# A change to a kernel

A Trainium2 kernel in Tile. Each change is traced through the code before it is run; then its result is given, and at the end why.

## The inputs

From the reference program:

~~~python
D_MODEL = 1024
BATCH = 1
SEQ = 256
DEPTH = 2
N_META = 16
RMS_EPS = 1e-6
CONV_WIDTH = 4
SSD_HEADS = 16
SSD_HEAD_DIM = 64
SSD_WIDTH = SSD_HEADS * SSD_HEAD_DIM
SSD_GROUPS = 2
SSD_HEADS_PER_GROUP = SSD_HEADS // SSD_GROUPS
SSD_STATE = 128
SSD_CHUNK = 128
SSD_CONV_DIM = SSD_WIDTH + 2 * SSD_GROUPS * SSD_STATE
LRU_WIDTH = D_MODEL
LRU_HEADS = 16
LRU_BLOCK = LRU_WIDTH // LRU_HEADS
LRU_C = 8.0
PROJ_COLS = SSD_WIDTH + SSD_CONV_DIM + SSD_HEADS + 2 * LRU_WIDTH
MIX_WIDTH = SSD_WIDTH + LRU_WIDTH
POOL_WINDOWS = (2, 4, 8, 16)
POOL_GROUPS = len(POOL_WINDOWS)
POOL_GROUP_DIM = D_MODEL // POOL_GROUPS
POOL_MAX_WINDOW = 16
MOE_GROUPS = 4
MOE_EXPERTS_PER_GROUP = 4
MOE_EXPERTS = MOE_GROUPS * MOE_EXPERTS_PER_GROUP
MOE_TOP_K = 2
D_EXPERT = D_MODEL // 2
N_EVEN = (DEPTH + 1) // 2
N_ODD = DEPTH // 2
kernel_name = "hybrid_ssd_rglru_pool_hmoe_meta"
~~~

The reference program's inputs, by name, type and shape:

~~~text
x: float32 [1, 256, 1024]
meta_tokens: float32 [16, 1024]
norm_final: float32 [1024]
mix_norm_even: float32 [1, 1024]
w_in: float32 [1, 1024, 4624]
ssd_conv_w: float32 [1, 4, 1536]
ssd_conv_b: float32 [1, 1536]
ssd_dt_bias: float32 [1, 16]
ssd_a_log: float32 [1, 16]
ssd_d: float32 [1, 16]
ssd_norm: float32 [1, 1024]
lru_conv_w: float32 [1, 4, 1024]
lru_conv_b: float32 [1, 1024]
lru_w_a: float32 [1, 16, 64, 64]
lru_b_a: float32 [1, 1024]
lru_w_x: float32 [1, 16, 64, 64]
lru_b_x: float32 [1, 1024]
lru_lambda: float32 [1, 1024]
w_out: float32 [1, 2048, 1024]
mix_norm_odd: float32 [1, 1024]
pool_w: float32 [1, 4, 256, 256]
pool_b: float32 [1, 1024]
pool_scale: float32 [1, 1024]
ffn_norm: float32 [2, 1024]
router_group_w: float32 [2, 1024, 4]
router_group_b: float32 [2, 4]
router_expert_w: float32 [2, 1024, 16]
router_expert_b: float32 [2, 16]
expert_w_gate: float32 [2, 16, 1024, 512]
expert_w_up: float32 [2, 16, 1024, 512]
expert_w_down: float32 [2, 16, 512, 1024]
~~~

## The kernel

This version passes the check below. Parts that the changes do not touch are left out, as marked.

~~~python
from contextlib import ExitStack
import concourse.bass as bass
import concourse.tile as tile
from concourse import mybir
from concourse._compat import with_exitstack
from concourse.masks import make_identity
F32 = mybir.dt.float32
F32R = mybir.dt.float32r
I32 = mybir.dt.int32
AF = mybir.ActivationFunctionType
ALU = mybir.AluOpType
AX = mybir.AxisListType
D = 1024
KD = 8
NMETA = 16
T = 272
TOK = [(0, 16), (16, 128), (144, 128)]
NH = 16
NG = 4
NJ = 4
NE = 16
DE = 512
CAP = 64
RES0 = 3
COLD = 6060
# ... lines 26 to 31 left out
RANK = -200
SLACK = 60
EPS = 1e-6
NHS = 17
HSW = KD * T
TINY = 1.1754943508222875e-38
MARKS = None
def fr(ap):
    return ap.bitcast(F32R)
def ff(ap):
    return ap.bitcast(F32)
class Op:
    __slots__ = ("i", "prio", "eng", "fn", "dur", "func", "preds", "succs", "left", "tiles", "est", "start", "end",
                 "phase", "bytes", "what", "sig", "port")
class Program:
    FUNC_SETS = {"Exp": "e", "Tanh": "esg", "Silu": "s", "Gelu_apprx_tanh": "g", "Sqrt": "q"}
    def __init__(self, nc):
        self.nc = nc
        self.ops = []
        self.access = {}
        self.bufs = {}
        self.first = {}
        self.direct = False
        self.rank = 0
        self.phase = "start"
        self.barriers = []
        self.filler = None
    def tile(self, pool, shape, dtype, tag, bufs, name=None):
        ap = pool.tile(shape, dtype, tag=tag, name=name or tag, bufs=bufs)
        self.bufs[ap.tensor.name] = (tag, bufs)
        return ap
    def engine(self, eng, key):
        prog = self
        class Proxy:
            engine = eng
            def __getattr__(self, method):
                call = getattr(eng, method)
                def record(*a, **k):
                    if prog.direct:
                        return call(*a, **k)
                    out = k["out"] if "out" in k else a[0]
                    writes = [out] + ([k["accum_out"]] if k.get("accum_out") is not None else [])
                    skip = 0 if "out" in k else 1
                    reads = [v for v in list(a[skip:]) + [v for n, v in k.items() if n not in ("out", "accum_out")]
# ... lines 76 to 84 left out
        return Proxy()
    def region(self, ap):
        dims = [tuple(d) for d in ap.ap]
        step = dims[0][0]
        p0, f0 = divmod(ap.offset, step)
        return p0, p0 + dims[0][1], f0, f0 + sum(s * (n - 1) for s, n in dims[1:]) + 1
    @staticmethod
    def cols(ap):
        n = 1
        for _, m in list(ap.ap)[1:]:
            n *= m
        return n
    def in_psum(self, ap):
        return self.bufs.get(ap.tensor.name, ("",))[0] in ("ps", "wm")
    def cost(self, key, method, out, reads, k):
        n = self.cols(out)
        ps_ = any(self.in_psum(r) for r in reads) or self.in_psum(out)
        m = max([n] + [self.cols(r) for r in reads])
        scal = sum(isinstance(k.get(w), bass.AP) for w in ("scale", "bias", "scalar", "scalar1"))
        scal += sum(self.cols(r) == 1 for r in reads if n > 1) if not scal else 0
        if method == "dma_start":
            dims = [tuple(d) for d in (reads[0] if out.tensor.name in self.bufs else out).ap]
            row = dims[-1][1] if dims[-1][0] == 1 else 1
            total = 1
            for _, q in dims:
                total *= q
            return max(total * 4, total // row * 160) / (405.0 if row >= 512 else 358.0)
        if key == "PE":
            passes, per = (1, 1 if n >= 256 else 4) if reads[0].dtype == F32R else (2, 2)
            if method == "transpose":
                passes, per = 1, 2
            share = {64: 2, 32: 4, 16: 4}.get(out.ap[0][1], 1)
            return passes * max(n * per / 2.4 / share, self.cols(reads[0]) / 1.2) + 2
        if key == "A":
            return (51 if ps_ else 94) + m / 1.2 + 93 * (scal + (k.get("accum_out") is not None))
        if method == "memset":
            return 35 + 0.84 * m if key == "G" else 7 + 1.04 * m
        if key == "V":
            if method == "reciprocal":
                return 69 + 6.25 * m
            if method in ("tensor_scalar", "tensor_copy"):
                return 66 + (1.04 if ps_ else 0.52) * m + 61 * scal
            return 68 + 1.042 * m + 61 * scal
        if method in ("affine_select", "iota"):
            return 170 + 0.57 * m
        return 176 + m * 3.33 if method in ("tensor_scalar", "tensor_copy") else 148 + 2.1 * m
    def port(self, key, method, out, reads):
        wide = [r for r in reads if self.cols(r) > 1 and not self.in_psum(r)]
        if key == "G":
            return method in ("tensor_tensor", "tensor_scalar")
        return key == "V" and (len(wide) > 1 or (method in ("tensor_scalar", "tensor_copy") and len(wide) == 1
                                                 and not self.in_psum(out)))
    def fill(self, fn):
        op = Op()
        op.i, op.eng, op.fn, op.phase = -1, None, fn, "fill"
        self.filler = op
    def add(self, key, fn, reads, writes, dur, func=None):
# ... lines 142 to 146 left out
        op.bytes = 0
        op.port = False
        op.sig = getattr(self, "sig", None)
        if MARKS is not None:
# ... lines 151 to 154 left out
            op.what = "%s:%d" % (f.f_code.co_name, f.f_lineno)
        for ap, w in [(r, False) for r in reads] + [(x, True) for x in writes]:
            name = ap.tensor.name
            if name not in self.bufs:
                continue
            psum = self.bufs[name][0] in ("ps", "wm")
            reg = (0, 128, 0, 1 << 30) if psum else self.region(ap)
            seen = self.access.setdefault(name, [])
            keep = []
# ... lines 164 to 172 left out
            if name not in op.tiles:
                op.tiles.append(name)
            self.first.setdefault(name, op.i)
        self.ops.append(op)
        return op
    def barrier(self, fn):
        op = Op()
        op.i, op.eng, op.fn, op.dur, op.func = len(self.ops), None, fn, 0, None
        op.prio, op.preds, op.succs, op.tiles, op.phase, op.bytes = op.i, set(), [], [], self.phase, 0
        self.ops.append(op)
        self.barriers.append(op)
    LAT = {"PE": 230, "A": 120, "V": 120, "G": 120, "SP": 1000}
    def order(self, spare=99, slack=SLACK):
        ops = self.ops
        uses = {}
        for op in ops:
# ... lines 189 to 192 left out
            for t in op.tiles:
                uses[t] = uses.get(t, 0) + 1
        ends = {t: 0 for t in uses}
        by_tag = {}
        for t in sorted(uses, key=lambda t: self.first[t]):
            by_tag.setdefault(self.bufs[t][0], []).append(t)
        free = {}
# ... lines 200 to 213 left out
        last = 0
# ... lines 215 to 219 left out
        def admit(op):
            if op.eng == "SP":
                return
            if op.i > limit:
                parked.append(op)
            else:
                ready[op.eng].append(op)
# ... lines 227 to 347 left out
    def issue(self):
        self.direct = True
        names = []
        for op in self.order():
            r = op.fn()
            if MARKS is not None and r is not None and hasattr(r, "ins"):
                MARKS.append((r.ins.name, op))
# ... lines 355 to 364 left out
):
    nc = tc.nc
    prog = Program(nc)
    V, A, G, PE, SP = (prog.engine(e, k) for e, k in (
        (nc.vector, "V"), (nc.scalar, "A"), (nc.gpsimd, "G"), (nc.tensor, "PE"), (nc.sync, "SP")))
    const = ctx.enter_context(tc.tile_pool(name="const", bufs=1))
    hsp = ctx.enter_context(tc.tile_pool(name="hsp", bufs=NHS))
    bp = ctx.enter_context(tc.tile_pool(name="bp", bufs=1))
    psp = ctx.enter_context(tc.tile_pool(name="psp", bufs=7, space=bass.MemoryType.PSUM))
    def ps(name):
        return prog.tile(psp, [128, 512], F32, "ps", 7, name)
    def one(name, shape, dt=F32):
        return prog.tile(const, shape, dt, name, 1, name)
    def b4(name):
        return prog.tile(bp, [128, 1024], F32, "b4", 7, name)
    def b2(name):
        return prog.tile(bp, [128, 512], F32, "b2", 4, name)
    def b1(name):
        return prog.tile(bp, [128, T], F32, "b1", 6, name)
    def mark(name):
        prog.phase = name
    def dump(name, ap):
        if dbg is not None and name in dbg:
            SP.dma_start(out=dbg[name], in_=ap)
    live = [0]
    def hs(name):
        assert live[0] < NHS, name
        live[0] += 1
        return prog.tile(hsp, [128, HSW], F32, "hs", NHS, name)
    def hs_free(n=1):
        live[0] -= n
    pieces = {}
    wq = []
    def cols_piece(src, c0, parts=1):
        def load():
            t = hs("w")
            v = t[:, : KD * 256].rearrange("p (k f) -> p k f", f=256)
            n = KD // parts
            for i in range(parts):
                SP.dma_start(
                    out=v[:, i * n:(i + 1) * n, :],
                    in_=src[i * n * 128:(i + 1) * n * 128, c0:c0 + 256].rearrange("(k p) f -> p k f", p=128),
                )
            return v
        return load
    ends = []
    def slab_end(t, n=1):
        w = t.shape[1]
        for j in range(n):
            e, k, c = len(ends) // 8, len(ends) // 4 % 2, len(ends) % 4
            dst = t[:, w - 128 * (j + 1):w - 128 * j]
            SP.dma_start(out=dst, in_=expert_w_up[0, e].rearrange("(p k) f -> p k f", k=KD)[
                :, 6 + k, c * 128:(c + 1) * 128])
            ends.append(dst)
        if len(ends) == 16:
            pieces[("u", 0, 0, 3)] = [[ends[8 * e_ + 4 * k_:8 * e_ + 4 * k_ + 4] for k_ in range(2)] for e_ in range(2)]
    def gu_piece(w, l, p, q):
        def load():
            t = hs("w")
            v = t[:, : 4 * 512].rearrange("p (e k f) -> p e k f", e=2, f=512)
            SP.dma_start(out=v, in_=w[l, 2 * p:2 * p + 2].rearrange("e (p k) f -> p e k f", k=KD)[
                :, :, 2 * q:2 * q + 2, :])
            if (l, p) == (0, 1) and len(ends) < 9:
                slab_end(t)
            return [v[:, 0], v[:, 1]]
        return load
    expert_w = dict(g=expert_w_gate, u=expert_w_up)
    def early_gu(l, kind):
        parts = []
        for e in range(2):
            v = b4("ew").rearrange("p (k f) -> p k f", f=512)
            SP.dma_start(out=v, in_=expert_w[kind][l, e].rearrange("(p k) f -> p k f", k=KD)[:, 6:8, :])
            parts.append(v)
        pieces[(kind, l, 0, 3)] = parts
    def dn_rows(p):
        return p < 7
    def dn_cols(l, p):
        c = [(256 * q, 256) for q in range(4)]
        return c[:3] + [(768, 128), (896, 128)] if (l, p) == (1, 7) else c
    def dn_row_piece(l, p, j):
        def load():
            t = hs("w")
            v = t[:, : 2 * D].rearrange("p (e f) -> p e f", e=2)
            SP.dma_start(out=v, in_=expert_w_down[l, 2 * p:2 * p + 2, (j // 2) * 256:(j // 2) * 256 + 256, :].rearrange(
                "e (p i) f -> p e i f", i=2)[:, :, j % 2, :])
            if (l, p) == (0, 0):
                slab_end(t)
            return v
        return load
    def dn_piece(l, p, c0, n):
        def load():
            t = hs("w")
            v = t[:, : 8 * n].rearrange("p (e j f) -> p e j f", e=2, f=n)
            SP.dma_start(out=v.rearrange("p e j f -> p (e j) f"),
                         in_=expert_w_down[l, 2 * p:2 * p + 2, :, c0:c0 + n].rearrange(
                             "e (j p) f -> p (e j) f", p=128))
            return v
        return load
    def gain_piece():
        t = hs("gfin")[:, 0:D]
        SP.dma_start(out=t, in_=norm_final.partition_broadcast(128))
        return t
    def pool_piece():
        t = hs("w")
        v = t[:, : 8 * 256].rearrange("p (k f) -> p k f", f=256)
        SP.dma_start(out=v, in_=pool_w[0].rearrange("g (k p) f -> p (g k) f", p=128))
        return v
# ... lines 472 to 492 left out
                    wq.append((("d", l, p, c[0]), dn_piece(l, p, *c)))
            if l == 0 and p == 6:
                wq.append((("pool",), pool_piece))
    wpos = [0]
    RES = [0]
    def pump(reserve=None, most=99):
        reserve = RES[0] if reserve is None else reserve
        while wpos[0] < len(wq) and live[0] < NHS - reserve and most > 0:
            most -= 1
            key, fn = wq[wpos[0]]
            pieces[key] = fn()
            wpos[0] += 1
    ident = one("ident", [128, 128], F32)
    identr = one("identr", [128, 128], F32R)
    ones = one("ones", [128, 128], F32)
    mle = one("mle", [128, 128], F32)
    mgt = one("mgt", [128, 128], F32)
    mgtr = one("mgtr", [16, 16], F32R)
    onesr = one("onesr", [128, 128], F32R)
    mltr = one("mltr", [128, 128], F32R)
    mlt0 = one("mlt0", [16, 128], F32R)
    quarters = one("quarters", [128, 16], F32)
    least = one("least", [128, 4, 4], F32)
    iota64 = one("iota64", [128, CAP], F32)
    first16 = one("first16", [128, 1], F32)
    prm_a = one("prm_a", [128, 108], F32)
    prm_b = one("prm_b", [128, 72], F32)
    gain_e = one("gain_e", [128, 2, KD], F32)
    dtb = one("dtb", [128, NH], F32)
    alog = one("alog", [128, NH], F32)
    dsk16 = one("dsk16", [128, NH], F32)
    dsk = one("dsk", [128, KD], F32)
    rw = one("rw", [128, 2, KD, 20], F32)
    rb = one("rb", [128, 2, 20], F32)
    hT = one("hT", [128, KD, T], F32)
    eps_t = one("eps_t", [128, 1], F32)
    def softplus(dst, v, n):
        t = b1("sp")
        av, y, s, s2, q = (t[:, i * n:i * n + n] for i in range(5))
        V.scalar_tensor_tensor(av, v, -1.0, v, op0=ALU.mult, op1=ALU.max)
        A.activation(y, av, AF.Exp, scale=-1.0)
        V.tensor_scalar(s, y, 2.0, None, op0=ALU.add)
        V.reciprocal(s, s)
        V.tensor_tensor(s, s, y, op=ALU.mult)
        V.tensor_tensor(s2, s, s, op=ALU.mult)
        V.tensor_scalar(q, s2, 1.0 / 15.0, None, op0=ALU.mult)
        for c in (13, 11, 9, 7, 5, 3):
            V.scalar_tensor_tensor(q, q, 1.0 / c, s2, op0=ALU.add, op1=ALU.mult)
        V.scalar_tensor_tensor(s, q, 1.0, s, op0=ALU.add, op1=ALU.mult)
        V.tensor_scalar(av, v, 0.0, None, op0=ALU.max)
        V.scalar_tensor_tensor(dst, s, 2.0, av, op0=ALU.mult, op1=ALU.add)
    def mixer0():
        SPLIT_IN = [(0, 4, A, V), (4, 2, A, V), (6, 2, A, G)]
        SPLIT_OUT = [(0, 4, A, V), (4, 2, A, V), (6, 2, A, G)]
        plans = {}
        NST = 26
        def split_bufs():
            return tuple(fr(b4(t)).rearrange("p (k f) -> p k f", k=4) for t in ("wh", "wl"))
        def split_part(step, parts, k0, n, eh, el):
            w = pieces[("s", step)][:, k0:k0 + n, :]
            wh, wl = (t[:, k0 % 4:k0 % 4 + n, :] for t in parts[k0 // 4])
            if eh is A:
                A.copy(wh, w)
            elif eh is not None:
                eh.tensor_scalar(wh, w, 1.0, None, op0=ALU.mult)
            if el is not None:
                return el.tensor_tensor(wl, w, ff(wh), op=ALU.subtract)
        def split_half(step, h):
            parts = plans.setdefault(step, [])
            parts.append(split_bufs())
            for k0, n, eh, el in SPLIT_IN if step < 18 else SPLIT_OUT:
                if k0 // 4 == h:
                    split_part(step, parts, k0, n, eh, el)
            if h:
                hs_free()
        def project_k(step, k, outs, xh, xl, cols=(0, 1)):
            wh, wl = plans[step][k // 4]
            for m in cols:
                ms_ = slice(m * 128, (m + 1) * 128)
                o = outs[m][:, :T]
                PE.matmul(o, wh[:, k % 4, ms_], xh[:, k, :], start=(k == 0), stop=False)
                PE.matmul(o, wh[:, k % 4, ms_], xl[:, k, :], start=False, stop=False)
                PE.matmul(o, wl[:, k % 4, ms_], xh[:, k, :], start=False, stop=(k == KD - 1))
            if k % 4 == 3 and step + 1 < NST and cols[0] == 0:
                split_half(step + 1, k // 4)
        def project(step, xh, xl):
            outs = [ps("pj"), ps("pj")]
            for cols in ((0,), (1,)) if step == NST - 1 else ((0, 1),):
                for k in range(KD):
                    project_k(step, k, outs, xh, xl, cols)
            return outs
# ... lines 584 to 590 left out
        SP.dma_start(out=pm, in_=mix_norm_even.rearrange("j (t p) -> (j t) p", p=128))
        prog.add("G", lambda: make_identity(nc, ident), [], [ident], 500)
        G.memset(ones, 1.0)
        jk = hs("jk")
# ... lines 595 to 597 left out
        pump(6, 1)
        wdt = b1("wdt")[:, :128].rearrange("p (k c) -> p k c", k=KD)
        pa = mts[:108, D:D + 128]
        pb = mts[:72, D + 128:D + 256]
        prm = []
        for dst, srcs in ((pa, (ssd_conv_w[0], ssd_conv_b, ssd_norm, lru_conv_w[0], lru_conv_b)), (None, ()),
# ... lines 604 to 610 left out
            for src in srcs:
                n = src.shape[0] * src.shape[1] // 128
                prm.append((dst[r:r + n, :], src.rearrange("j (t p) -> (j t) p", p=128)))
                r += n
        for l in range(2):
            prm.append((gain_e[:, l, :], ffn_norm[l].rearrange("(p k) -> p k", k=KD)))
            prm.append((rw[:, l, :, 0:4], router_group_w[l].rearrange("(k p) c -> p k c", p=128)))
            prm.append((rw[:, l, :, 4:20], router_expert_w[l].rearrange("(k p) c -> p k c", p=128)))
            prm.append((rb[:, l, 0:4], router_group_b[l].partition_broadcast(128)))
            prm.append((rb[:, l, 4:20], router_expert_b[l].partition_broadcast(128)))
        while prm:
            for _ in range(5):
                if prm:
                    dst, src = prm.pop(0)
                    SP.dma_start(out=dst, in_=src)
            pump(4, 1)
        mlt = b1("mlt")[:, :128]
        for t, cmp, sgn in ((mle, ALU.is_ge, 1), (mlt, ALU.is_gt, 1), (mgt, ALU.is_gt, -1)):
            G.affine_select(out=t, in_=ones, pattern=[[sgn, 128]], compare_op=cmp, fill=0.0, base=0,
                            channel_multiplier=-sgn)
        G.affine_select(out=least, in_=ones[:, 0:16].rearrange("p (a b) -> p a b", a=4),
                        pattern=[[1, 4], [-1, 4]], compare_op=ALU.is_gt, fill=0.0, base=0, channel_multiplier=0)
        G.tensor_tensor(quarters, ident[:, 0:16], ident[:, 32:48], op=ALU.add)
        for c in (64, 96):
            G.tensor_tensor(quarters, quarters, ident[:, c:c + 16], op=ALU.add)
        G.tensor_scalar(least, least, -TINY, None, op0=ALU.mult)
        G.affine_select(out=first16, in_=ones[:, 0:1], pattern=[[0, 1]], compare_op=ALU.is_gt, fill=0.0, base=16,
                        channel_multiplier=-1)
        G.tensor_scalar(identr, ident, 1.0, None, op0=ALU.mult)
        G.tensor_scalar(mgtr, mgt[:16, :16], 1.0, None, op0=ALU.mult)
        G.tensor_scalar(onesr, ones, 1.0, None, op0=ALU.mult)
        G.tensor_scalar(mltr, mlt, 1.0, None, op0=ALU.mult)
        G.memset(ff(mlt0), 0.0)
        for c in (0, 32):
            G.tensor_scalar(mlt0[:, c:c + 16], mlt[:16, 0:16], 1.0, None, op0=ALU.mult)
        G.iota(iota64, pattern=[[1, CAP]], base=1, channel_multiplier=0, allow_small_or_imprecise_dtypes=True)
        toks = [mt, xs[:, 0, :], xs[:, 1, :]]
        V.memset(eps_t, EPS)
        ss = one("ss", [128, 4], F32)
        rs = one("rs", [128, 3], F32)
        sq = one("sq0", [128, 3], F32)
        xh = one("xh0", [128, 3], F32)
        s0 = one("s0", [16, 2], F32)
        V.memset(ss, 1.0)
        A.activation(rs[:, 0:1], eps_t, AF.Sqrt)
        wb = prog.tile(psp, [128, 512], F32, "wm", 1, "wm")
        prog.fill(lambda: nc.tensor.transpose(wb[:, 0:128], ident, ident))
        A.activation(jk[:, 0:D], toks[1], AF.Square, accum_out=ss[:, 1:2])
        V.scalar_tensor_tensor(jk[:, D:D + 512], toks[2][:, 512:D], 1.0, toks[2][:, 512:D], op0=ALU.mult,
# ... lines 660 to 673 left out
        for i in (1, 2):
            for h in range(2):
                raw[i, h] = ps("raw")
                for j in range(4):
                    k = 4 * h + j
                    PE.transpose(raw[i, h][:, j * 128:(j + 1) * 128], toks[i][:, k * 128:(k + 1) * 128], ident)
        pmt = ps("pmt")
        for k in range(KD):
            PE.transpose(pmt[:, k * 16:k * 16 + 16], mt[:, k * 128:(k + 1) * 128], ident[:16, :16])
        mne = one("mne", [128, KD], F32)
        PE.transpose(pmt[:, 128:136], pm, ident[:8, :8])
        A.copy(mne, pmt[:, 128:136])
        def evac(e, i, h):
            dst = hT[:, 4 * h:4 * h + 4, 128 * i - 112:128 * i + 16]
            src = raw[i, h].rearrange("p (k t) -> p k t", k=4)
            return e.copy(dst, src) if e is A else e.tensor_copy(dst, src)
        evac(V, 1, 0)
        evac(A, 1, 1)
# ... lines 692 to 694 left out
        def normed(i, h, e):
            sl = slice(512 * h, 512 * h + 512)
            dst, src = (xm[:, sl], mt[:, sl]) if i == 0 else (xn[:, i - 1, sl], toks[i][:, sl])
            r = rs[:16, 0:1] if i == 0 else rs[:, i:i + 1]
            if e is A:
                A.activation(dst, src, AF.Copy, scale=r)
            else:
                V.tensor_scalar(dst, src, r, None, op0=ALU.mult)
# ... lines 703 to 713 left out
        def produce(k):
            b = ps("xn")
            kk = slice(k * 128, (k + 1) * 128)
            for i in (1, 2):
                PE.transpose(b[:, 128 * i - 112:128 * i + 16], xn[:, i - 1, kk], ident)
            PE.transpose(b[:, 0:16], xm[:, kk], ident[:16, :16])
            A.activation(Xh[:, k, :], b[:, :T], AF.Copy, scale=mne[:, k:k + 1])
            V.scalar_tensor_tensor(Xl[:, k, :], b[:, :T], mne[:, k:k + 1], ff(Xh[:, k, :]),
                                   op0=ALU.mult, op1=ALU.subtract)
        for k in range(KD + 2):
# ... lines 724 to 728 left out
            if k >= 2:
                project_k(0, k - 2, outs0, Xh, Xl)
        A.copy(hT[:, :, 0:16], pmt[:, 0:128].rearrange("p (k t) -> p k t", k=KD))
        hs_free()
        hs_free(3)
# ... lines 734 to 742 left out
        def conv_params():
            pt = ps("pt")
            PE.transpose(pt[:, :108], pa, ident[:108, :108])
            V.tensor_copy(prm_a, pt[:, :108])
        def params():
            pt = ps("pt")
            PE.transpose(pt[:, :72], pb, ident[:72, :72])
            V.tensor_copy(prm_b, pt[:, :72])
            V.tensor_copy(dsk[0:64, :], dsk16[0:64, 0::2])
# ... lines 752 to 760 left out
        def router_params():
            for l in range(2):
                V.tensor_tensor(rw[:, l], rw[:, l],
                                prm_b[:, 56 + 8 * l:64 + 8 * l, None].to_broadcast([128, KD, 20]), op=ALU.mult)
        st = {}
        def conv(pso, dst, w, b, t):
            A.activation(dst, pso[:, :T], AF.Identity, scale=w[:, 3, t:t + 1], bias=b[:, t:t + 1])
            for j in (1, 2, 3):
                V.scalar_tensor_tensor(dst[:, j:], pso[:, :T - j], w[:, 3 - j, t:t + 1], dst[:, j:],
                                       op0=ALU.mult, op1=ALU.add)
        silu_pend = []
        def flush_silu():
            while silu_pend:
                ap = silu_pend.pop(0)
                A.activation(ap, ap, AF.Silu)
        def post(step, outs):
            if step <= 5:
# ... lines 778 to 782 left out
            elif step <= 9:
                for m in range(2):
                    A.copy(st["z"][:, 2 * (step - 6) + m, :], outs[m][:, :T])
            elif step <= 13:
                for m in range(2):
                    t = 2 * (step - 10) + m
                    conv(outs[m], st["xb"][:, t, :], lcw, lcb, t)
            else:
                for m in range(2):
                    A.copy(st["gt"][:, 2 * (step - 14) + m, :], outs[m][:, :T])
        def act_tile(name):
            return hs(name).rearrange("p (k t) -> p k t", k=KD)
        def dt_proj():
            p = ps("dtp")
            for k2 in range(2):
                for a_ in (Xh, Xl):
                    for q in range(4):
                        k = 4 * k2 + q
                        PE.matmul(p[32 * q:32 * q + 16, :T], wdt[:, k, :], ff(a_[:, k, :]),
                                  start=(k2 == 0 and a_ is Xh), stop=(k2 == 1 and a_ is Xl))
            dtT = b1("dtT")
            G.memset(dtT, 0.0)
            for q in range(4):
                A.copy(dtT[32 * q:32 * q + 16], p[32 * q:32 * q + 16, :T])
            st["dtT"] = dtT
        dt, adt = one("dt", [128, 3, NH]), one("adt", [128, 3, NH])
        adh, adl = one("adh", [16, NH], F32R), one("adl", [16, NH], F32R)
        acs = one("acs", [128, 2, NH])
        def dt_chain():
            p = ps("dtt")
            dtr = one("dtr", [128, 3, NH])
            V.memset(dtr[:, 0, :], 0.0)
            for i, (o, sz) in enumerate(TOK):
                PE.matmul(p[:sz, i * 16:i * 16 + 16], st["dtT"][:, o:o + sz], quarters, start=True, stop=True)
                V.tensor_tensor(dtr[:sz, i, :], p[:sz, i * 16:i * 16 + 16], dtb[:sz], op=ALU.add)
            f = "p i h -> p (i h)"
            softplus(dt.rearrange(f), dtr.rearrange(f), 3 * NH)
            V.scalar_tensor_tensor(adt, dt, -1.0, aexp[:, None, :].to_broadcast([128, 3, NH]),
                                   op0=ALU.mult, op1=ALU.mult)
            V.tensor_copy(adh, adt[:16, 0, :])
            V.tensor_tensor(adl, adt[:16, 0, :], ff(adh), op=ALU.subtract)
            p = ps("acs")
            for c in (1, 2):
                PE.matmul(p[:, c * 16:c * 16 + 16], mle, adt[:, c, :], start=True, stop=True)
            V.tensor_copy(acs, p[:, 16:48].rearrange("p (c h) -> p c h", c=2))
            p = ps("acT")
            for c in (1, 2):
                PE.transpose(p[:16, (c - 1) * 128:c * 128], acs[:, c - 1, :], ident)
            ach, acl = (fr(b1(n)[:16, 0:256]) for n in ("ach", "acl"))
            st["ac"] = ach, acl
            A.copy(ach, p[:16, 0:256])
            V.tensor_tensor(acl, p[:16, 0:256], ff(ach), op=ALU.subtract)
        def tok_major_x(i):
            o, sz = TOK[i]
            dst = st["xdt"][i]
            for hf in range(2):
                p = ps("xtp")
                for t in range(4):
                    PE.transpose(p[:sz, t * 128:(t + 1) * 128], st["xT"][:, hf * 4 + t, o:o + sz], ident)
                V.tensor_tensor(
                    dst[:, hf * 512:(hf + 1) * 512].rearrange("p (h c) -> p h c", c=64),
                    p[:sz, :].rearrange("p (h c) -> p h c", c=64),
                    dt[:sz, i, hf * 8:hf * 8 + 8, None].to_broadcast([sz, 8, 64]), op=ALU.mult)
        def tok_major_b(i):
            o, sz = TOK[i]
            p = ps("btp")
            for g in range(2):
                PE.transpose(p[:sz, g * 128:(g + 1) * 128], st["BC"][:, g, o:o + sz], ident)
            A.copy(st["Bt"][:sz, i, :], p[:sz, 0:256])
        def decays():
            p = ps("dec")
            for i in range(2):
                sz = TOK[i][1]
                PE.matmul(p[:sz, i * 16:i * 16 + 16], mgt[:sz, :sz], adt[:sz, i, :], start=True, stop=True)
            PE.matmul(p[:, 32:48], ones, adt[:, 1, :], start=True, stop=True)
            dec = one("dec", [128, 3, NH])
            A.activation(dec[:16, 0, :], p[:16, 0:16], AF.Exp)
            A.activation(dec[:, 1:3, :].rearrange("p i h -> p (i h)"), p[:, 16:48], AF.Exp)
            st["dec"] = dec
        def xdd(i):
            sz = TOK[i][1]
            e = V if i == 0 else G
            e.tensor_tensor(
                st["xdd"][i].rearrange("p (h c) -> p h c", c=64),
                st["xdt"][i].rearrange("p (h c) -> p h c", c=64),
                st["dec"][:sz, i, :, None].to_broadcast([sz, 16, 64]), op=ALU.mult)
        def states():
            S1, S2 = st["S"]
            for g in range(2):
                p = ps("st0")
                PE.matmul(p, st["Bt"][:16, 0, g * 128:(g + 1) * 128], st["xdd"][0][:, g * 512:(g + 1) * 512],
                          start=True, stop=True)
                A.copy(S1[:, g * 512:(g + 1) * 512], p)
            for g in range(2):
                p = ps("st1")
# ... lines 878 to 905 left out
        def chunk0():
            r0h, r0l = (fr(b1(n)[:16, 0:256]).rearrange("p (h l) -> p h l", h=NH) for n in ("r0h", "r0l"))
            for dst, src in ((r0h, adh), (r0l, adl)):
                G.tensor_tensor(dst, mle[:16, None, :16].to_broadcast([16, NH, 16]),
                                ff(src)[:, :, None].to_broadcast([16, NH, 16]), op=ALU.mult)
            p = ps("sg0")
            f = "p h l -> p (h l)"
            PE.matmul(p[:16, :256], mgtr, r0h.rearrange(f), start=True, stop=False)
            PE.matmul(p[:16, :256], mgtr, r0l.rearrange(f), start=False, stop=True)
            m0 = b1("m0")[:16, 0:256].rearrange("p (h l) -> p h l", h=NH)
# ... lines 916 to 984 left out
        def split_act(src_hi_lo, val, k):
            hi, lo = src_hi_lo
            A.copy(hi[:, k, :], val)
            V.tensor_tensor(lo[:, k, :], val, ff(hi[:, k, :]), op=ALU.subtract)
        def group_root():
            st["rg"] = [b1("rg") for _ in range(2)]
            for g in range(2):
                A.activation(st["rg"][g], st["gs"][g][:, :T], AF.Sqrt, scale=1.0 / 512.0, bias=eps_t)
        def group_norm():
            for g in range(2):
                rg = st["rg"][g]
                V.reciprocal(rg, rg)
                for t in range(4):
                    k = 4 * g + t
                    v = st["xT"][:, k, :]
                    V.scalar_tensor_tensor(v, v, gnorm[:, k:k + 1], rg, op0=ALU.mult, op1=ALU.mult)
                    split_act(st["ys"], v, k)
        def lru_gates(t):
            xb = st["xb"][:, t, :]
            pr, pi = ps("lr"), ps("li")
            PE.matmul(pr[:, :T], st["lw"][:, 0, t, :], xb, start=True, stop=True)
            PE.matmul(pi[:, :T], st["lw"][:, 1, t, :], xb, start=True, stop=True)
            thr = st["la"][:, t, :]
            thi = b1("thi")
            A.activation(thr, pr[:, :T], AF.Tanh, scale=0.5, bias=hba[:, 0, t:t + 1])
            A.activation(thi, pi[:, :T], AF.Tanh, scale=0.5, bias=hba[:, 1, t:t + 1])
            A.activation(st["lq"][:, t, :], thr, AF.Tanh, scale=sp2[:, t:t + 1], bias=sp2[:, t:t + 1])
            A.activation(thr, thr, AF.Exp, scale=sp4n[:, t:t + 1], bias=sp4n[:, t:t + 1])
            V.scalar_tensor_tensor(xb, thi, 1.0, xb, op0=ALU.add, op1=ALU.mult)
        def lru_sqrt(t0, t1):
            A.activation(st["lq"][:, t0:t1, :], st["lq"][:, t0:t1, :], AF.Sqrt, scale=0.25)
        def lru_scan(t):
            a, q, w = st["la"][:, t, :], st["lq"][:, t, :], st["xb"][:, t, :]
            V.scalar_tensor_tensor(q, a, 1.0, q, op0=ALU.add, op1=ALU.mult)
            V.tensor_tensor(q, q, w, op=ALU.mult)
            V.tensor_scalar(q[:, 0:1], w[:, 0:1], 0.5, None, op0=ALU.mult)
            V.tensor_tensor_scan(w, a, q, 0.0, op0=ALU.mult, op1=ALU.add)
        def lru_out(t):
            w, gt = st["xb"][:, t, :], st["gt"][:, t, :]
            V.tensor_tensor(w, w, gt, op=ALU.mult)
            split_act(st["yl"], w, t)
        def load_lw():
            lw = hs("lw")[:, : 2 * KD * 128].rearrange("p (w t j) -> p w t j", w=2, t=KD)
            st["lw"] = lw
            G.memset(lw, 0.0)
            for wi, src in enumerate((lru_w_a, lru_w_x)):
                for hf in range(2):
                    A.dma_start(
                        out=lw[64 * hf:64 * hf + 64, wi, :, 64 * hf:64 * hf + 64],
                        in_=src[0].rearrange("(t a) i j -> a i t j", a=2)[hf])
        side = {}
        def at(step, fn, *a):
            side.setdefault(step, []).append((fn, a))
        def alloc_hl(key):
            st[key] = [fr(hs(key)).rearrange("p (k t) -> p k t", k=KD) for _ in range(2)]
        def alloc_x():
            xd = hs("xdt")
            st["xdt"] = [st["BCt"][:16, 4 * T:4 * T + D], xd[:, 0:D], xd[:, D:2 * D]]
            xe = hs("xdd")
            st["xdd"] = [xe[:16, D:2 * D], xe[:, 0:D]]
            st["Bt"] = b2("Bt").rearrange("p (i n) -> p i n", i=2)
        def alloc_s():
            s = hs("S")
            st["S"] = [s[:, 0:D], s[:, D:2 * D]]
# ... lines 1049 to 1099 left out
        def gelu():
            A.activation(st["gt"], st["gt"], AF.Gelu_apprx_tanh)
# ... lines 1102 to 1106 left out
        for step in range(NST):
# ... lines 1108 to 1129 left out
            flush_silu()
            for fn, a in side.get(step, ()):
                fn(*a)
            if step < 18:
                post(step, outs)
            else:
                for m in range(2):
                    k = 2 * ((step - 18) % 4) + m
                    V.tensor_tensor(hT[:, k, :], outs[m][:, :T], hT[:, k, :], op=ALU.add)
                if step in (21, 25):
                    hs_free(2)
                if step >= 22:
                    rows(0, step - 22, step == 22, step == 25)
            if step == 17:
                hs_free(2)
    ms = {}
    def rows(l, kp, first, last):
        tl = TOK if l == 0 else TOK[1:]
        nt = len(tl)
        order = (1, 2, 0) if l == 0 else (0, 1)
        if first:
            ms["hn"] = [fr(hs("hnt") if sz == 128 else b4("hn0")) for _, sz in tl]
            if l == 0:
                G.memset(ff(ms["hn"][0]), 0.0)
            ms["pl"] = ps("pl")
            ms["ss"] = one("mss", [128, nt, 4])
            V.memset(ms["ss"], 0.0)
            A.activation(one("sqrt%d" % l, [128, 1]), hT[:, 2 * kp, 16:17], AF.Sqrt, scale=0.0, bias=eps_t)
            if l == 0:
                ms["hm"] = b2("hm")[:, : KD * 48].rearrange("p (k t) -> p k t", k=KD)
                G.memset(ms["hm"], 0.0)
        pl = ms["pl"]
        by = {}
        for k in (2 * kp, 2 * kp + 1):
            by[k] = [hT[:, k, o:o + sz] for o, sz in tl]
            if l == 0:
                V.tensor_copy(ms["hm"][:, k, :].rearrange("p (a t) -> p a t", t=16)[:, 0::2, :],
                              hT[:, k, None, 0:16].to_broadcast([128, 2, 16]))
                by[k][0] = ms["hm"][:, k, :]
            for i in order:
                PE.matmul(pl[:by[k][i].shape[1], i * 20:i * 20 + 20], by[k][i], rw[:, l, k, :],
                          start=(first and k % 2 == 0 and i == order[0]),
                          stop=False)
            if not last:
                continue
            sq = b1("sq")[:, :256]
            A.activation(sq, hT[:, k, 16:], AF.Square)
            if l == 0:
                sq0 = b1("sq0")[:, :48]
                A.activation(sq0, by[k][0], AF.Square)
                PE.matmul(pl[:48, 60:61], sq0, ones[:, 0:1], start=False, stop=False)
            for i in range(nt - 2, nt):
                o = tl[i][0] - 16
                PE.matmul(pl[:, 60 + i:61 + i], sq[:, o:o + 128], ones[:, 0:1], start=False,
                          stop=(k % 2 == 1 and i == nt - 1))
        for i, (o, sz) in enumerate(tl):
            b = ps("tk")
            n = 48 if sz == 16 else sz
            for j in range(2):
                PE.transpose(b[:n, j * 128:(j + 1) * 128], by[2 * kp + j][i], ident)
            src = b[:, 0:256].rearrange("p (q k) -> p q k", k=KD)
            hi, lo = (ms["hn"][i][:, s * D:(s + 1) * D].rearrange("p (k q) -> p q k", k=KD)[:, 32 * kp:32 * kp + 32, :]
                      for s in ((0, 0) if sz == 16 else (0, 1)))
            r0 = 32 if sz == 16 else 0
            if not last:
                A.activation(b[:n, 256:512], b[:n, 0:256], AF.Square, accum_out=ms["ss"][:n, i, kp:kp + 1])
            A.copy(hi[:n], src[:n])
            V.tensor_tensor(lo[r0:n], src[r0:n], ff(hi[r0:n]), op=ALU.subtract)
    def prelude(l):
        tl = TOK if l == 0 else TOK[1:]
        nt = len(tl)
        def sm(name, shape, dt=F32):
            return one(name, [128] + shape, dt)
        pl = ms["pl"]
        rs, sq, xh = sm("mrs", [nt]), sm("msq", [nt]), sm("mxh", [nt])
        lg = sm("lg", [nt, 20])
        if l == 0:
# ... lines 1207 to 1209 left out
        for n, i, j in ((128, 1, 3), (48, 0, 1)) if l == 0 else ():
            V.tensor_tensor(var[:n, i:j], pl[:n, 60 + i:60 + j], var[:n, i:j], op=ALU.add)
        A.activation(sq, var, AF.Sqrt, scale=1.0 / D, bias=eps_t)
        V.tensor_scalar(xh, var, -0.5 / D, -0.5 * EPS, op0=ALU.mult, op1=ALU.add)
# ... lines 1214 to 1216 left out
        V.scalar_tensor_tensor(rs, sq, 1.5, rs, op0=ALU.add, op1=ALU.mult)
        for i, (_, sz) in enumerate(tl):
            n = 48 if sz == 16 else sz
            V.scalar_tensor_tensor(lg[:n, i, :], pl[:n, i * 20:i * 20 + 20], rs[:n, i:i + 1], rb[:n, l, :],
                                   op0=ALU.mult, op1=ALU.add)
        lq = lg.rearrange("p i (g j) -> p (i g) j", j=4)
# ... lines 1223 to 1241 left out
        if l == 0:
            PE.matmul(pr[:, 0:16], mlt0, selr[:16, 0, :], start=True, stop=False)
            PE.matmul(pr[:, 16:48], onesr[:16], selr[:16, 0, None, :].to_broadcast([16, 2, NE]), start=False, stop=False)
        PE.matmul(pr[:, (nt - 2) * 16:nt * 16], mltr, selr[:, nt - 2:].rearrange(f), start=(l == 1), stop=False)
        PE.matmul(pr[:, nt * 16 - 16:nt * 16], onesr, selr[:, nt - 2, :], start=False, stop=True)
        rm = sm("rm", [nt, NE])
        V.scalar_tensor_tensor(rm, pr[:, : nt * 16].rearrange("p (i e) -> p i e", i=nt), 1.0, sel,
                               op0=ALU.add, op1=ALU.mult)
        ms.update(rm=rm, rs=rs)
# ... lines 1251 to 1293 left out
    def moe(l):
        mark(f"moe{l}")
        tl = TOK if l == 0 else TOK[1:]
        nt = len(tl)
        NT = T if l == 0 else 256
# ... lines 1299 to 1305 left out
        def build_S(Q):
            S = fr(b4("S")[:, : nt * 256]).rearrange("p (i s) -> p i s", i=nt)
            for i in range(nt):
                V.tensor_tensor(S[:, i, :].rearrange("p (e r) -> p e r", e=4),
                                rm[:, i, 4 * Q:4 * Q + 4, None].to_broadcast([128, 4, CAP]),
                                iota64[:, None, :].to_broadcast([128, 4, CAP]), op=ALU.is_equal)
            S_t[Q] = S
        def gather_cols(S, n, k0=0, k1=KD):
            for k in range(k0, k1):
                p = ps("xgp")
                parts = [(i, s) for i, (_, sz) in enumerate(tl) for s in range(1 if sz == 16 else 2)]
                for c, (i, s) in enumerate(parts):
                    PE.matmul(p[:, :n], hn[i][:, s * D + k * 128:s * D + (k + 1) * 128], S[:, i, :n],
                              start=(c == 0), stop=(c == len(parts) - 1))
                A.activation(xgh[k // 4][:, k % 4, :n], p[:, :n], AF.Copy, scale=gain_e[:, l, k:k + 1])
        def gather(Q):
            gather_cols(S_t[Q], 256)
# ... lines 1323 to 1340 left out
        def gate_up(p, gs, gb, ub):
            if p:
                for q in range(4):
                    gu_quarter("g", gb, p, q)
            sg = b2("sg")
            A.activation(sg, gb, AF.Silu, scale=gs[:, 1:2])
            if p:
                ub = ps("ub")
                for q in range(4):
                    gu_quarter("u", ub, p, q)
            V.scalar_tensor_tensor(sg, ub, gs[:, 1:2], sg, op0=ALU.mult, op1=ALU.mult)
            return sg
        def ptrans(S, g3):
# ... lines 1354 to 1363 left out
            gs = prog.tile(bp, [128, 2], F32, "gs", 3, "gs")
# ... lines 1365 to 1370 left out
            return Pt, gs
        def hidden_t(sg, by_row=False):
            tp = ps("htp")
            for j in range(4):
                src = sg[:, (j // 2) * 256:(j // 2) * 256 + 256].rearrange("p (q i) -> p i q", i=2)[:, j % 2, :]
                PE.transpose(tp[:, j * 128:(j + 1) * 128], src if by_row else sg[:, j * 128:(j + 1) * 128], ident)
            ht = b2("ht").rearrange("p (j s) -> p j s", j=4)
            A.copy(ht.rearrange("p j s -> p (j s)"), tp)
            return ht
        def scale_y(y, yb, gs, c0, n):
            yh, yl = (t[:, c0:c0 + n] for t in y)
            A.activation(yh, yb, AF.Copy, scale=gs[:, 0:1])
            V.scalar_tensor_tensor(yl, yb, gs[:, 0:1], ff(yh), op0=ALU.mult, op1=ALU.subtract)
# ... lines 1384 to 1542 left out
        G.affine_select(out=own2, in_=own2, pattern=[[0, 4], [1, 128]], compare_op=ALU.is_ge, fill=0.0, base=0,
                        channel_multiplier=-1)
        G.affine_select(out=bm[:, :, 0:16], in_=bm[:, :, 0:16], pattern=[[32, 4], [0, 16]], compare_op=ALU.is_ge,
                        fill=0.0, base=NMETA - 1, channel_multiplier=-1)
# ... lines 1547 to 1598 left out
        A.activation(own2, own2, AF.Copy, scale=rs[:, 2:3])
# ... lines 1600 to 1612 left out
        ms["pl"] = pl = ps("pl")
# ... lines 1614 to 1666 left out
    HELD = [4, 4, 4, 4, 4, 4, 7, 7, 9, 10, 11, 13, 12, 8, 11, 10, 8, 8, 6, 6, 6, 4, 4, 4, 4, 4]
    ROOM = [min(NHS - HELD[j] + j - i for j in range(i, 26)) for i in range(26)]
# ... lines 1669 to 1688 left out
_INS = ['x', 'meta_tokens', 'norm_final', 'mix_norm_even', 'w_in', 'ssd_conv_w', 'ssd_conv_b', 'ssd_dt_bias',
# ... lines 1690 to 1692 left out
_OUTS = [((1, 256, 1024), 'float32')]
def kernel(**inputs):
# ... lines 1695 to 1701 left out
    for name in _INS:
        a = _np.ascontiguousarray(inputs[name])
        arrays[f"in_{name}_dram"] = a
        args.append(nc.dram_tensor(f"in_{name}_dram", a.shape, _mybir.dt.from_np(a.dtype), kind="ExternalInput").ap())
    for i, (shape, dtype) in enumerate(_OUTS):
        dt = _mybir.dt.from_np(_np.dtype(dtype))
        args.append(nc.dram_tensor(f"out_{i}_dram", shape, dt, kind="ExternalOutput").ap())
# ... lines 1709 to 1713 left out
~~~

## The check

Each version is built for the chip and then run in the instruction-level simulator with its race detector on. The run must end, and the outputs must be finite and agree with the reference within bounds. A version can fail by a data race, a semaphore race, a deadlock, NaN or inf, wrong values, a read of memory that it has not written, or a refusal by the build. The simulator fills memory that was never written with NaN and refuses most reads of bytes that still belong to an earlier tile. Tile gives a tile its slot at its first write; tiles of one tag take their slots in the order in which the code first writes them, while other ready work may be reordered; a deadlock over slots is found when the kernel is built. The race detector takes semaphore waits and drains, with what follows from them, as order. Queue order serves between TensorE's matmuls and transposes, except in the row-tile case below; on another engine it does not order a compute instruction's write after an earlier compute instruction's read, whatever the distance. It also counts as data races, when nothing orders them, two engines on one PSUM bank and 32-partition quadrant, reads included; two matmuls from different row tiles of one tiling mode into one bank and quadrant; and two Pool instructions in which different Q7 cores both read or both write the same 16 partitions, the cores being counted from each operand's start partition. A wait on an engine's compute instruction covers its earlier compute instructions. Most reads of SBUF or PSUM bytes last written under another tensor's name are refused, padding included.

## Change 1, to the kernel above

~~~diff
--- before.py
+++ after.py
@@ -113,7 +113,7 @@
             passes, per = (1, 1 if n >= 256 else 4) if reads[0].dtype == F32R else (2, 2)
             if method == "transpose":
                 passes, per = 1, 2
-            share = {64: 2, 32: 4, 16: 4}.get(out.ap[0][1], 1)
+            share = {64: 2, 32: 4, 20: 4, 16: 4}.get(out.ap[0][1], 1)
             return passes * max(n * per / 2.4 / share, self.cols(reads[0]) / 1.2) + 2
         if key == "A":
             return (51 if ps_ else 94) + m / 1.2 + 93 * (scal + (k.get("accum_out") is not None))
@@ -511,7 +511,7 @@
     onesr = one("onesr", [128, 128], F32R)
     mltr = one("mltr", [128, 128], F32R)
     mlt0 = one("mlt0", [16, 128], F32R)
-    quarters = one("quarters", [128, 16], F32)
+    quarters = one("quarters", [128, 20], F32)
     least = one("least", [128, 4, 4], F32)
     iota64 = one("iota64", [128, CAP], F32)
     first16 = one("first16", [128, 1], F32)
@@ -630,9 +630,9 @@
                             channel_multiplier=-sgn)
         G.affine_select(out=least, in_=ones[:, 0:16].rearrange("p (a b) -> p a b", a=4),
                         pattern=[[1, 4], [-1, 4]], compare_op=ALU.is_gt, fill=0.0, base=0, channel_multiplier=0)
-        G.tensor_tensor(quarters, ident[:, 0:16], ident[:, 32:48], op=ALU.add)
+        G.tensor_tensor(quarters, ident[:, 0:20], ident[:, 32:52], op=ALU.add)
         for c in (64, 96):
-            G.tensor_tensor(quarters, quarters, ident[:, c:c + 16], op=ALU.add)
+            G.tensor_tensor(quarters, quarters, ident[:, c:c + 20], op=ALU.add)
         G.tensor_scalar(least, least, -TINY, None, op0=ALU.mult)
         G.affine_select(out=first16, in_=ones[:, 0:1], pattern=[[0, 1]], compare_op=ALU.is_gt, fill=0.0, base=16,
                         channel_multiplier=-1)
@@ -813,7 +813,7 @@
             dtr = one("dtr", [128, 3, NH])
             V.memset(dtr[:, 0, :], 0.0)
             for i, (o, sz) in enumerate(TOK):
-                PE.matmul(p[:sz, i * 16:i * 16 + 16], st["dtT"][:, o:o + sz], quarters, start=True, stop=True)
+                PE.matmul(p[:sz, i * 16:i * 16 + 16], st["dtT"][:, o:o + sz], quarters[:, 0:16], start=True, stop=True)
                 V.tensor_tensor(dtr[:sz, i, :], p[:sz, i * 16:i * 16 + 16], dtb[:sz], op=ALU.add)
             f = "p i h -> p (i h)"
             softplus(dt.rearrange(f), dtr.rearrange(f), 3 * NH)
@@ -1154,11 +1154,22 @@
             ms["pl"] = ps("pl")
             ms["ss"] = one("mss", [128, nt, 4])
             V.memset(ms["ss"], 0.0)
+            ms["lgT"] = b1("lgT")
+            G.memset(ms["lgT"], 0.0)
             A.activation(one("sqrt%d" % l, [128, 1]), hT[:, 2 * kp, 16:17], AF.Sqrt, scale=0.0, bias=eps_t)
             if l == 0:
                 ms["hm"] = b2("hm")[:, : KD * 48].rearrange("p (k t) -> p k t", k=KD)
                 G.memset(ms["hm"], 0.0)
         pl = ms["pl"]
+        if last:
+            for i in order:
+                o, sz = tl[i]
+                if sz == 16:
+                    for k in range(6):
+                        PE.matmul(pl[:48, 0:20], ms["hm"][:, k, :], rw[:, l, k, :], start=False, stop=False)
+                else:
+                    PE.matmul(pl[:, i * 20:i * 20 + 20], ms["lgT"][:, o:o + sz], quarters, start=(i == order[0]),
+                              stop=False)
         by = {}
         for k in (2 * kp, 2 * kp + 1):
             by[k] = [hT[:, k, o:o + sz] for o, sz in tl]
@@ -1166,12 +1177,10 @@
                 V.tensor_copy(ms["hm"][:, k, :].rearrange("p (a t) -> p a t", t=16)[:, 0::2, :],
                               hT[:, k, None, 0:16].to_broadcast([128, 2, 16]))
                 by[k][0] = ms["hm"][:, k, :]
-            for i in order:
-                PE.matmul(pl[:by[k][i].shape[1], i * 20:i * 20 + 20], by[k][i], rw[:, l, k, :],
-                          start=(first and k % 2 == 0 and i == order[0]),
-                          stop=False)
             if not last:
                 continue
+            for i in order:
+                PE.matmul(pl[:by[k][i].shape[1], i * 20:i * 20 + 20], by[k][i], rw[:, l, k, :], start=False, stop=False)
             sq = b1("sq")[:, :256]
             A.activation(sq, hT[:, k, 16:], AF.Square)
             if l == 0:
@@ -1182,6 +1191,13 @@
                 o = tl[i][0] - 16
                 PE.matmul(pl[:, 60 + i:61 + i], sq[:, o:o + 128], ones[:, 0:1], start=False,
                           stop=(k % 2 == 1 and i == nt - 1))
+        if kp == 2:
+            lp = ps("lp")
+            for k in range(6):
+                q = 32 * (k % 4)
+                PE.matmul(lp[q:q + 20, :T], rw[:, l, k, :], hT[:, k, :], start=(k < 4), stop=(k > 1))
+            for q in range(4):
+                A.copy(ms["lgT"][32 * q:32 * q + 20], lp[32 * q:32 * q + 20, :T])
         for i, (o, sz) in enumerate(tl):
             b = ps("tk")
             n = 48 if sz == 16 else sz
~~~

### Trace

1. The diff, hunk by hunk.
- `cost`: `share` gains the key 20; this touches the host-side timing model only.
- `quarters` grows from [128,16] to [128,20], summed from `ident` columns 0:20, 32:52, 64:84, 96:116 on GpSimd.
- `dt_chain`: the rhs becomes `quarters[:, 0:16]`.
- `rows`, on `first`: a new `b1("lgT")` tile [128,272], tag b1 (6 slots), zeroed by `G.memset`.
- `rows`, on `last`: new matmuls into `pl`, with `lgT` times `quarters` for 128-token tiles and six `hm` matmuls for the meta tile.
- The per-k router matmuls now run only when `last` (k = 6, 7), all with `start=False`.
- `rows`, at `kp == 2`: a new PSUM tile `lp` (tag ps), six column-tiled matmuls, four ScalarE copies into `lgT`.

2. `quarters`. Entry [p,j] is 1 where p is j, 32+j, 64+j or 96+j. For j < 20 the four bands do not overlap, and the widest slice, 96:116, lies inside 128 columns. Columns 0:16 hold what they held before, so `dt_chain` computes the same product with a [128,16] rhs. Each GpSimd op starts at partition 0 for all operands, so every core reads the partitions it wrote itself. Growth is 16 bytes per partition.

3. The `lp` loop, with `q = 32 * (k % 4)`, `start=(k < 4)`, `stop=(k > 1)`:
- k=0: q 0, start. k=1: q 32, start.
- k=2: q 64, start and stop. k=3: q 96, start and stop.
- k=4: q 0, accumulate, stop. k=5: q 32, accumulate, stop.

Do four starts in one bank erase each other? The Trainium skill, PSUM — Partial Sum Buffer, states that a first matmul clears written-bits only in the quadrants it writes, and that groups in different quadrants of a bank are independent. Twenty partitions from 0, 32, 64 or 96 stay in one quadrant each, so k=4 adds onto k=0 and k=5 onto k=1. All six have K=128, so they are column tiles and not row tiles, and queue order serves. The output is 272 fp32 columns, under 512. lhsT `rw[:, l, k, :]` is [128,20] and rhs `hT[:, k, :]` is [128,272], both plain F32 in SBUF.

4. Are `hT[:, 0:6, :]` final at `kp == 2`? In layer 0, `rows(0, step - 22, ...)` follows the add for `k = 2 * ((step - 18) % 4) + m`. Step 22 finishes k 0,1, step 23 k 2,3, step 24 k 4,5. The call with kp 2 is at step 24, so all six are complete.

5. Does the read of `hT[:, k, 0:16]` meet unwritten bytes? `A.copy(hT[:, :, 0:16], pmt...)` writes them under the name `hT`, and the step adds rewrite them. Column t of `lp` depends only on column t of `hT`. The fold reads `lgT` columns 16:144 and 144:272, so columns 0:16 are computed and never used.

6. `lgT`. The copies read `lp[32q:32q+20, :T]`, exactly the partitions and columns written in step 3; partitions 20 to 31 of each quadrant are never read. Source and destination start on the same partition. The memset covers all 128 partitions, so rows 20:32 of each band are 0 and meet zero rows of `quarters`, giving 0 with no NaN. The memset, the copies and the matmul read go through the `G`, `A` and `PE` proxies with `lgT` registered by `prog.tile`, and Tile adds the semaphores. The loop variable `q` is reused later only inside strings.

7. The fold. `lgT[:, o:o+128].T @ quarters` gives out[t,j] = sum over the four bands of lgT[32q+j, t]. That is (k0+k4) + (k1+k5) + k2 + k3, the router sum over k 0 to 5. The k = 6, 7 matmuls add the rest. The arithmetic is fp32 with a changed summation order.

8. Written-bits of `pl`, l = 0, `order = (1, 2, 0)`:
- i=1: columns 20:40, 128 partitions, `start=True`; bits clear over the whole bank in all four quadrants.
- i=2: columns 40:60, bits clear, so it overwrites.
- i=0: `pl[:48, 0:20]`, k=0 overwrites, k 1 to 5 accumulate.
- k=6, 7: all three blocks accumulate.
- columns 60:61, 61:62, 62:63: clear at k=6 so they overwrite, and accumulate at k=7.

This is the idiom of one start per bank with disjoint columns. For l = 1, `order = (0, 1)`: i=0 starts on columns 0:20, i=1 overwrites 20:40, and squares go to 60 and 61. No `pl` matmul now precedes the start, since at kp 0 to 2 `if not last: continue` stands before the per-k matmuls, and at kp 3 the fold stands before the `for k` loop. The closing `stop` is unchanged.

9. `hm[:, k, :]` for k 0 to 5: zeroed at `first`, and filled by `V.tensor_copy` at kp 0, 1 and 2, which still stands before the `continue`. At kp 3 all six are written. Shape [128,48] matches `pl[:48, ...]`. The moved matmuls took only their own waits with them; `by` still feeds the transposes.

10. Slots. `lgT` holds one b1 slot from kp 0 to the start of kp 3. Could six slots run out? In layer 0, `sq` and `sq0` appear only at `last`, after the fold has read `lgT`, and each is freed by its matmuls. At worst `lgT` and four square tiles make five. `rg` and `thi` are consumed by work that feeds the out-projection, ahead of step 22. The b1 tiles of `moe` and `mixer1` are left out.

11. PSUM tag ps has 7 slots. `pl` is now first written at kp 3 instead of kp 0, and a slot is given at first write, so it holds a bank for less time. `lp` lives only inside kp 2, before `pl`. The peak does not rise: two `pj`, up to three `tk`, and one of `lp` or `pl`. `Program.order` sorts a tag's tiles by `self.first`, the first op that touches them, not by the `ps("pl")` call, so the late write is ordered correctly. Most of `order` is left out. Only ScalarE reads `lp`, after TensorE, and Tile serialises same-bank pairs of engines.

12. Weighing. No printed line shows a fault: accumulation flags, shapes, coverage and values all close. The riskiest new access is the matmul reading all 128 partitions of `ms["lgT"][:, o:o + sz]`, closed by `G.memset(ms["lgT"], 0.0)`. Next is the late start on `pl`, closed by `start=(i == order[0])`. The remaining risks lie in unseen code: b1 pressure, and a changed schedule from the new order. The forecast is a pass.

Verdict before the run: it passes the check (chance of passing: 80 in 100).

### Result

The version passed the check.

## Why change 1 passed

A near version read memory that it had not written, or went out of bounds:

~~~text
RuntimeError: Attempt to read data for psum tensor pl_409 (id: 117) accessed memory that's potentially conflicting with
  - pj_429 (line 60, id: 127)
~~~

From that version to this one:

~~~diff
--- before.py
+++ after.py
@@ -1165,7 +1165,10 @@
             for i in order:
                 o, sz = tl[i]
-                for r0 in (0, 32) if sz == 16 else (0,):
-                    PE.matmul(pl[r0:r0 + sz, i * 20:i * 20 + 20], ms["lgT"][:, o:o + sz], quarters,
-                              start=(i == order[0]), stop=False)
+                if sz == 16:
+                    for k in range(6):
+                        PE.matmul(pl[:48, 0:20], ms["hm"][:, k, :], rw[:, l, k, :], start=False, stop=False)
+                else:
+                    PE.matmul(pl[:, i * 20:i * 20 + 20], ms["lgT"][:, o:o + sz], quarters, start=(i == order[0]),
+                              stop=False)
         by = {}
         for k in (2 * kp, 2 * kp + 1):
~~~

The place most likely to break is the meta-token block `pl[:48, 0:20]` in layer 0. `prelude` reads it whole: with `n = 48 if sz == 16 else sz`, the op into `lg[:n, i, :]` takes `pl[:n, i * 20:i * 20 + 20]`. Here the six matmuls `PE.matmul(pl[:48, 0:20], ms["hm"][:, k, :], rw[:, l, k, :], start=False, stop=False)` write all 48 partitions. At k=0 they overwrite, because `start=(i == order[0])` on i=1 cleared the bank's bits in all four quadrants. Partitions 16:32 get zeros from `G.memset(ms["hm"], 0.0)`.

The near version looped `for r0 in (0, 32)` and wrote only `pl[0:16]` and `pl[32:48]`. The Trainium skill, PSUM — Partial Sum Buffer, states the deciding rule: a matmul sets the written-bits of its output columns on every partition of a quadrant it touches, leaving the unnamed partitions' data untouched. Partitions 16:32, columns 0:20, thus had bits set over bytes the bank's earlier tile left. The message fits: a read of `pl_409` conflicting with `pj_429`. It names no instruction; likely it is the k=6 matmul with `start=False` onto `pl[:48, 0:20]`, accumulating onto those bytes.

The original kernel was protected because the first write to that block, the k=0 matmul through `by[k][0]`, spanned 48 partitions with bits clear. The chip is not run.

The trace in hindsight. Step 8 decided it: `pl[:48, 0:20]` overwrites at k=0, then accumulates; step 9 matched 48 to `hm`. Step 12 ranked the `lgT` read first, while the near version's run puts the real danger at the 48-partition cover of the meta block, which step 8 closed without asking about partitions 16:32. Steps 10 and 11 rested on left-out lines: the b1 tiles of `moe` and `mixer1`, and most of `order`. The pass settles, for the simulator, those doubts: b1 and ps slots suffice, and the changed schedule shows no race.

To carry over. When a change replaces the first matmul into a PSUM block that later `start=False` matmuls or readers cover, check that in each quadrant the new first write spans every partition they cover there, since a partial write sets the written-bits of its columns on the whole quadrant and leaves an earlier tile's bytes there.
